# A change to a kernel

A Trainium2 kernel in raw Bass. Each change is traced through the code before it is run; then its result is given, and at the end why.

## The inputs

From the reference program:

~~~python
D_MODEL = 1024
BATCH = 1
SEQ = 1024
DEPTH = 1
DEC_BATCH = 8
DEC_SEQ = 8
PAST_LEN = 2048
PAGE_SIZE = 128
HEAD_DIM = 64
A_WIDTH = D_MODEL // 2
N_HEADS_A = A_WIDTH // HEAD_DIM
IDX_HEADS = 4
IDX_DIM = 64
IDX_SCALE = (IDX_HEADS * IDX_DIM) ** -0.5
ATT_SCALE = HEAD_DIM ** -0.5
TOPK_MAX = 256
Q_BLOCK = 128
REL_BUCKETS = 32
REL_MAX_DIST = 128
HEAD_B = 64
B_WIDTH = D_MODEL // 2
N_HEADS_B = B_WIDTH // HEAD_B
D_DECAY = 64
D_AAA = 64
D_GATE = 128
GN_EPS = 64e-5
D_FF = 4 * D_MODEL
RMS_EPS = 1e-6
RWKV_SPLIT = (B_WIDTH, D_DECAY, B_WIDTH, B_WIDTH, D_AAA, D_GATE)
RWKV_COLS = 3 * B_WIDTH + D_DECAY + D_AAA + D_GATE
RWKV_OFF = 3 * A_WIDTH + IDX_HEADS * IDX_DIM + IDX_DIM + IDX_HEADS
SPLIT_SIZES = (A_WIDTH, A_WIDTH, A_WIDTH, IDX_HEADS * IDX_DIM, IDX_DIM, IDX_HEADS, RWKV_COLS, D_MODEL, D_MODEL)
N_COLS = RWKV_OFF + RWKV_COLS + 2 * D_MODEL
kernel_name = 'hybrid_dsa_rwkv7_gated_step'
~~~

The reference program's inputs, by name, type and shape:

~~~text
x_prompt: float32 [1, 1024, 1024]
x_sample: float32 [8, 8, 1024]
cache_k: float32 [160, 128, 8, 64]
cache_v: float32 [160, 128, 8, 64]
cache_idx_k: float32 [160, 128, 64]
state_wkv: float32 [8, 8, 64, 64]
state_shift: float32 [8, 1024]
page_table: int32 [8, 16]
rel_bias: float32 [32, 8]
norm_mix: float32 [1024]
w_in: float32 [1024, 5700]
rwkv_mu: float32 [1792]
rwkv_w0: float32 [512]
rwkv_w2: float32 [64, 512]
rwkv_a0: float32 [512]
rwkv_a2: float32 [64, 512]
rwkv_g2: float32 [128, 512]
rwkv_k_k: float32 [512]
rwkv_k_a: float32 [512]
rwkv_r_k: float32 [8, 64]
rwkv_ln_w: float32 [512]
rwkv_ln_b: float32 [512]
w_branch_a: float32 [512, 1024]
w_branch_b: float32 [512, 1024]
w_out: float32 [1024, 1024]
norm_mlp: float32 [1024]
w_mlp_in: float32 [1024, 4096]
w_mlp_out: float32 [4096, 1024]
norm_final: float32 [1024]
~~~

## The kernel

This version passes the check below. Parts that the changes do not touch are left out, as marked.

~~~python
import itertools
from contextlib import ExitStack
import concourse.bass as bass
import numpy as np
from concourse import mybir
F32 = mybir.dt.float32
BF16 = mybir.dt.bfloat16
I32 = mybir.dt.int32
ALU = mybir.AluOpType
ACT = mybir.ActivationFunctionType
AX = mybir.AxisListType
ds = bass.ds
D = 1024
KO = D // 128
TP = 1024
NB, ST = 8, 8
TS = NB * ST
NT = TP + TS
NTX = NT + NB
PAST, PAGE = 2048, 128
NPG = PAST // PAGE
HA, DH = 8, 64
HP = HA // 2
# ... lines 24 to 28 left out
W_RW = 1860
W_R, W_WD, W_RK, W_RV, W_AD, W_GD = (W_RW + o for o in (0, 512, 576, 1088, 1600, 1664))
W_GA, W_GB = 3652, 4676
B_QI, B_KI, B_R, B_RK, B_RV, B_LO, B_GD, B_Q, B_K, B_V, NBLK = 0, 2, 3, 7, 11, 15, 16, 17, 21, 25, 29
# ... lines 33 to 43 left out
    def sb(self, name, shape, dt=F32, stack=None):
        return (stack or self.stack).enter_context(self.nc.sbuf_tensor(self._name(name), shape, dt))
    def ps(self, name, shape, stack):
        return stack.enter_context(self.nc.psum_tensor(self._name(name), shape, F32))
    def sem(self, name):
        self.sems.append(self.counts.enter_context(self.nc.semaphore(self._name(name))))
        return self.sems[-1]
# ... lines 51 to 56 left out
                def _(sp):
                    for s in self.sems:
                        sp.sem_clear(s)
    def dram(self, name, shape, dt=F32):
        return self.nc.dram_tensor(name, shape, dt, kind="Internal").ap()
class Chain:
    def __init__(self, eng, sem):
        self.eng, self.sem, self.n, self.seen = eng, sem, 0, 0
    def mark(self, ins):
        self.n += 1
        ins.then_inc(self.sem, 1)
# ... lines 68 to 71 left out
    def done(self, ins):
        self.mark(ins)
        self.wait()
# ... lines 75 to 86 left out
        def _(pool):
            nc.gpsimd.memset(p.ident[:, :], 0.0).then_inc(s, 1)
            nc.gpsimd.memset(p.halves[:, :], 0.0).then_inc(s, 1)
            nc.gpsimd.memset(p.ones[:, :], 1.0).then_inc(s, 1)
            pool.wait_ge(s, 3)
            nc.gpsimd.affine_select(out=p.ident[:, :], in_=p.ident[:, :], compare_op=ALU.not_equal, fill=1.0,
                                    base=0, pattern=[[-1, 128]], channel_multiplier=1).then_inc(s, 1)
            pool.wait_ge(s, 4)
            nc.gpsimd.memset(p.halves[0:64, 0:64], 1.0).then_inc(s, 1)
            pool.wait_ge(s, 5)
            nc.gpsimd.memset(p.halves[64:128, 64:128], 1.0).then_inc(s, 1)
            pool.wait_ge(s, 6)
def settle(p, eng, name):
    eng.sem_inc(p.settled[name])
def load_x(nc, p, x_prompt, x_sample, state_shift):
# ... lines 102 to 105 left out
    turned, kept = p.sem("x_turned"), p.sem("xT_kept")
# ... lines 107 to 109 left out
    xs = x_sample.rearrange("b t d -> (b t) d")
    with own, nc.Block() as block:
# ... lines 112 to 147 left out
        def evacuate(eng, copy, half):
            def one(n, b, rows):
                eng.wait_ge(turned, n + 1)
                src = ps[:, b, half, :].rearrange("p (k t) -> p k t", k=4)[:, :, 0:rows]
# ... lines 152 to 157 left out
        def _(act):
            evacuate(act, nc.scalar.copy, 0)
        @block.vector
        def _(dve):
            evacuate(dve, nc.vector.tensor_copy, 1)
def norm_t(nc, p, x, gain, out=None):
# ... lines 164 to 170 left out
    g_in, squared, summed, rooted, chain = (p.sem(n) for n in ("gain_in", "squared", "summed", "rooted", "norm_chain"))
    with own, nc.Block() as block:
        @block.sync
        def _(sp):
            with nc.allow_non_contiguous_dma(reason="one gain per channel"):
                sp.dma_start(g[:, :], gain.rearrange("(k p) -> p k", p=128)).then_inc(g_in, 16)
        @block.gpsimd
        def _(pool):
            nc.gpsimd.memset(eps[:, :], 1e-6).then_inc(g_in, 1)
# ... lines 180 to 194 left out
        def _(pe):
            n = 0
            for c, (t0, w) in enumerate(CH):
                for k in range(KO):
                    pe.wait_ge(squared, n + 1)
                    nc.tensor.matmul(ps[:, c, 0:w], p.ones[:, :], sq[:, n % 4, 0:w], start=(k == 0),
                                     stop=(k == KO - 1)).then_inc(summed, 1)
                    n += 1
        @block.vector
        def _(dve):
            chain_ = Chain(dve, chain)
            dve.wait_ge(g_in, 17)
            for c, (t0, w) in enumerate(CH):
                dve.wait_ge(rooted, c + 1)
                chain_.done(nc.vector.reciprocal(rs[:, c, 0:w], rs[:, c, 0:w]))
                for k in range(KO):
                    chain_.mark(nc.vector.scalar_tensor_tensor(
                        out=out[:, k, t0:t0 + w], in0=x[:, k, t0:t0 + w], scalar=g[:, k:k + 1],
                        in1=rs[:, c, 0:w], op0=ALU.mult, op1=ALU.mult))
            chain_.wait()
NI = TP // 128
SEARCHED = [i for i in range(NI) if (i + 1) * 128 > TOPK]
S_OFF = {i: sum((j + 1) * 128 for j in SEARCHED if j < i) for i in SEARCHED}
S_ALL = sum((i + 1) * 128 for i in SEARCHED)
M_OFF = [sum((j + 1) * 128 for j in range(i)) for i in range(NI + 1)]
NKS = PAST + TS
def causal_masks(nc, p, stack):
# ... lines 222 to 224 left out
    with nc.Block() as block:
        @block.gpsimd
        def _(pool):
# ... lines 228 to 233 left out
            nc.gpsimd.affine_select(out=v, in_=v, compare_op=ALU.is_ge, fill=NEG, base=0,
                                    pattern=[[-ST, NB], [-1, ST]], channel_multiplier=1).then_inc(s, 1)
            pool.wait_ge(s, 4)
            nc.gpsimd.affine_select(out=v, in_=v, compare_op=ALU.is_ge, fill=NEG, base=ST - 1,
# ... lines 238 to 244 stand in the diff
    SLOTS, RING = 4, 4
    w = sb("w_pr", [128, SLOTS, KO * 128])
    stage = sb("stage_pr", [128, 2, NTX])
    qi, kw = sb("qi", [128, 2, NTX]), sb("kw", [68, NTX])
    ki = sb("ki", [128, NT])
    rel = sb("relu_dots", [128, RING, 512])
    pt = sb("page_ids", [1, NB * NPG], I32)
    pages = sb("idx_pages", [128, NB, NPG * 64])
    kt = sb("idx_keys_T", [128, 2, TP])
    qw = sb("qi_and_weights", [128, 2 * IH, TS])
# ... lines 255 to 278 stand in the diff
    page_in = [[p.sem(f"ps_page_in{b}_{by}") for by in ("sp", "act")] for b in range(NB)]
# ... lines 280 to 288 stand in the diff
    NU = len(units)
    tiles = [(j, 128, p.sc[:, S_OFF[i]:S_OFF[i] + (i + 1) * 128]) for j, i in enumerate(SEARCHED)]
# ... lines 291 to 297 stand in the diff
            .then_inc(page_in[b][by], 16)
    with own, nc.Block() as block:
        @block.sync
        def _(sp):
            def weights():
                for n, (parts, _, _) in enumerate(blocks):
# ... lines 304 to 306 left out
                    for c0, src in parts:
                        dst = w[:, n % SLOTS, :].rearrange("p (k c) -> p k c", k=KO)[:, :, c0:c0 + src.shape[1]]
                        sp.dma_start(dst, src.rearrange("(k p) c -> p k c", p=128)).then_inc(w_ready[n % SLOTS], 16)
            def key_pages():
# ... lines 311 to 317 stand in the diff
                sp.dma_start(pt[:, :], page_table.rearrange("b (o g) -> o (b g)", o=1)).then_inc(S["pt_in"], 16)
# ... lines 319 to 324 stand in the diff
                sp.dma_start(shift_sample, last[1:1 + NB, :]).then_inc(S["last_out"], 16)
                yield 18.0
                sp.wait_ge(S["kw_stored"], 16)
                for e in range(2):
                    sp.dma_start(ki[64 * e:64 * e + 64, :], p.proj[B_KI, 0:64, 0:NT]).then_inc(S["ki_in"], 16)
# ... lines 330 to 335 left out
                sp.dma_start(p.bias_d.rearrange("h p m -> p h m"), eb[:, :, :]).then_inc(S["nb_kept"], 16)
                yield NEW + 1.0
                sp.wait_ge(S["q_stored"], 32)
                for h in range(IH):
                    for e in range(2):
                        src = p.proj[B_QI + h // 2, 64 * (h % 2):64 * (h % 2) + 64, TP:NT]
# ... lines 342 to 347 stand in the diff
            sp.wait_ge(S["s_mask"], 1)
            for h in range(2):
                sp.dma_start(p.msk_d[:, h * ST:h * ST + ST, :], msk[:, :]).then_inc(S["m_kept"], 16)
            sp.wait_ge(S["m_kept"], 32)
            sp.wait_ge(S["h_kept"], 16)
# ... lines 353 to 358 stand in the diff
            def project():
                loads = [0] * SLOTS
                for n, (parts, width, _) in enumerate(blocks):
                    loads[n % SLOTS] += len(parts)
                    wk = w[:, n % SLOTS, :].rearrange("p (k c) -> p k c", k=KO)
                    for c, (t0, m) in enumerate(CHX):
                        q = 3 * n + c
                        for half in range(2):
# ... lines 367 to 369 left out
                            if half == 0 and q >= 2:
                                pe.wait_ge(S["kept"], q - 1)
# ... lines 372 to 416 left out
            def turn_pages(b, half):
# ... lines 418 to 422 left out
                else:
                    pe.wait_ge(S["kt_made"], 2 * b + half - 1)
# ... lines 425 to 428 left out
            def dots_past(b):
                s = b % 2
                pe.wait_ge(S["kt_made"], 2 * b + 2)
                pe.wait_ge(S["staged"], b + 1)
                if b >= 2:
                    pe.wait_ge(S["weighed"], 2 * b - 2)
                for g in range(NPG):
                    r0 = 64 * (g % 2)
                    o = s * 256 + (g // 2) * 32
                    ins = MM(B[:, 2 + g % 2, o:o + 32], kt[r0:r0 + 64, s, (g // 2) * 128:(g // 2) * 128 + 128],
# ... lines 439 to 452 stand in the diff
                        pe.wait_ge(S["scores_kept"], q - 1)
# ... lines 454 to 457 left out
            weave(project(), bias(), turn_last(), turn_kw(), dots_new(), past())
        @block.scalar
# ... lines 460 to 466 stand in the diff
                        act.wait_ge(S["made"], q + 1)
                        if n == 0:
# ... lines 469 to 479 stand in the diff
            def keep_last():
                yield 10.5
                act.wait_ge(S["last_turned"], 1)
                nc.scalar.copy(last[:, :], B[0:1 + NB, 2:4, :].rearrange("p a c -> p (a c)")).then_inc(S["last_kept"], 1)
            def key_pages():
                yield 0.0
                act.wait_ge(S["pt_in"], 16)
                for n, (b, g) in enumerate((b, g) for b in range(NB) for g in BY_ACT):
                    yield 1.2 * n
                    load_page(act, b, g, 1)
            def relu():
# ... lines 491 to 496 stand in the diff
                    nc.scalar.activation(rel[0:m, u % RING, 0:n], B[0:m, u % RING, 0:n], ACT.Relu).then_inc(S["relued"], 1)
# ... lines 498 to 511 stand in the diff
            ch = Chain(dve, S["chain"])
            ch.mark(V.memset(cnt[:, :], 0.0))
            ch.mark(V.memset(zeros[:, :], 0.0))
            ch.mark(V.memset(p.lo[TS:128, nj - 1:nj], 0.0))
            ch.done(V.memset(p.hi[TS:128, nj - 1:nj], 0.0))
            V.memset(eb[:, :, NE:NW], 0.0).then_inc(S["nb_sub"], 1)
# ... lines 518 to 524 left out
            for g in range(3):
# ... lines 526 to 528 left out
                src = B[0:r, g % 2, 0:a * 128].rearrange("p (a c) -> p a c", a=a)[:, :, 0:68]
                V.tensor_copy(kn[0:r, 4 * g:4 * g + a, :], src).then_inc(S["kw_rows"], 1)
# ... lines 531 to 570 left out
                V.tensor_copy(p.ss[0:TS, q * 512:q * 512 + 512], B[0:TS, 4 + q % 2, :]).then_inc(S["scores_kept"], 1)
# ... lines 572 to 597 left out
            for i in range(NI):
                if i not in SEARCHED:
# ... lines 600 to 606 stand in the diff
                ch.mark(nc.vector.scalar_tensor_tensor(out=t, in0=x, scalar=p.lo[0:m, j:j + 1], in1=a,
                                                       op0=ALU.is_gt, op1=ALU.subtract))
# ... lines 609 to 614 left out
                out = msk[:, :] if i is None else p.mask[:, M_OFF[i]:M_OFF[i + 1]]
# ... lines 616 to 621 stand in the diff
VECS = ("w0", "a0", "k_k", "k_a", "r_k", "ln_w", "ln_b", "mu_r", "mu_k", "mu_v")
CK = 64
NC = TP // CK
LV = 5
def rwkv_constants():
# ... lines 627 to 634 left out
    half = lambda m: np.concatenate([m[0:64, 0:64], m[0:64, 0:64]], 0)
# ... lines 636 to 651 left out
def rwkv(nc, p, a, wkv_prompt, wkv_sample, const_d):
    own = ExitStack()
    w_in = a["w_in"]
    def sb(name, shape, dt=F32):
        return p.sb(name, shape, dt, stack=own)
    _, at = rwkv_constants()
    cst = sb("rwkv_const", [128, max(e for _, e in at.values())])
    def const(n):
# ... lines 660 to 669 stand in the diff
    lw, av, c, c2 = (sb(n, [128, NT]) for n in ("log_decay", "a_rate", "cum", "cum_before"))
    e1, e2, e3 = c, c2, lw
    kk, nrm, kn = (sb(n, [128, NT]) for n in ("kk", "kk_norm", "k_new"))
    bon, y = sb("bonus", [128, NT]), dif[2]
# ... lines 674 to 704 left out
    GB, TB, AVB, WXB, EB, SB, YB = 0, 1, 2, 3, 4, 6, 7
# ... lines 706 to 708 left out
    ROUND = {
# ... lines 710 to 716 left out
        "s_kept": NC - 1, "y1_made": 2, "y1_kept": 2, "so_made": 1, "so_kept": 1,
# ... lines 718 to 724 stand in the diff
    HS = [slice(64 * h, 64 * h + 64) for h in range(2)]
    Q = [slice(32 * q, 32 * q + 32) for q in range(4)]
    CROSS = ((0, 0), (1, 1), (0, 1), (1, 0))
    def mix_parts(x, d):
        xs_, ds_ = x[:, TP:NT].rearrange("p (b t) -> p b t", b=NB), d[:, TP:NT].rearrange("p (b t) -> p b t", b=NB)
        return [(d[:, 1:TP], x[:, 0:TP - 1], x[:, 1:TP]), (ds_[:, :, 1:ST], xs_[:, :, 0:ST - 1], xs_[:, :, 1:ST]),
                (ds_[:, :, 0], x[:, NT:NTX], xs_[:, :, 0])]
    def state(c_):
        return nf[:, 0, :] if c_ == 1 else st[:, c_, :]
# ... lines 734 to 754 stand in the diff
                    sp.wait_ge(S["bon_done"], i * 3)
                    sp.wait_ge(S["turned"], i * NI)
                    sp.wait_ge(S["s_turned"], i)
                for dst, blk, n in ((raw[1], B_RK, "raw_k"), (raw[0], B_R, "raw_r"), (raw[2], B_RV, "raw_v")):
                    sp.dma_start(dst[:, :], p.proj[blk + i]).then_inc(S[n], 16)
            def load_states(i):
                if i:
                    sp.wait_ge(S["out_s"], i * 32)
                for h in range(2):
# ... lines 764 to 769 stand in the diff
                    load_raw(i + 1)
# ... lines 771 to 785 left out
        def _(pool):
            ch = Chain(pool, S["pool"])
            ch.done(nc.gpsimd.memset(eps_gn[:, :], 64e-5))
            ch.done(nc.gpsimd.memset(xw[:, :, :], 0.0))
            for i in range(HP):
                if i:
                    pool.wait_ge(S["round_made"], i)
                for x_, d, n in ((raw[0], dif[0], "raw_r"), (raw[2], dif[2], "raw_v")):
                    pool.wait_ge(S[n], i * 16 + 16)
                    for o, i0, i1 in mix_parts(x_, d):
                        nc.gpsimd.tensor_tensor(o, i0, i1, ALU.subtract).then_inc(S["pool_dif"], 1)
                    nc.gpsimd.tensor_scalar(d[:, 0:1], x_[:, 0:1], -1.0, None, ALU.mult).then_inc(S["pool_dif"], 1)
        @block.tensor
        def _(pe):
            MM = nc.tensor.matmul
            steps = iter([(n, k) for n in range(NU) for k in range(KO)])
            def gate(count):
                for n, k in itertools.islice(steps, count):
                    w = CH[n // (2 * KO)][1]
                    if k == 0:
                        pe.wait_ge(gate_w[n % 2], 16 * (n // 2) + 16)
                        if n % (2 * KO) == 0:
                            pe.wait_ge(S["h_in"], 16 * (n // (2 * KO)) + 16)
                        if n:
                            pe.wait_ge(S["gate_kept"], n)
                    ins = MM(B[:, GB, 0:w], gw[:, n % 2, k, :], hc[:, k, 0:w], start=(k == 0), stop=(k == KO - 1))
                    if k == KO - 1:
                        ins.then_inc(S["gate_made"], 1)
            def prelude(i):
# ... lines 815 to 831 left out
                gate(16)
                pe.wait_ge(S["act_sa"], i * 6 + 6)
                pe.wait_ge(S["rk_made"], i + 1)
# ... lines 835 to 841 stand in the diff
                for t in (2 * g, 2 * g + 1):
# ... lines 843 to 1041 left out
            def normalise(i):
# ... lines 1043 to 1054 left out
                for c_, (t0, w) in enumerate(CH):
# ... lines 1056 to 1065 stand in the diff
                for g in range(4):
                    products(i, g)
                for l in range(LV):
                    for L in range(2):
                        level_p(i, L, l)
                    if l < 2:
# ... lines 1072 to 1083 stand in the diff
                    last_x(i, L)
# ... lines 1085 to 1102 left out
                for step in range(4, 9):
# ... lines 1104 to 1107 left out
                    if step < 8:
                        gate(2)
                normalise(i)
# ... lines 1111 to 1120 stand in the diff
                act.dma_start(gw[:, n % 2, :, :], w_in[:, col:col + 128].rearrange("(k p) c -> p k c", p=128))\
                    .then_inc(gate_w[n % 2], 16)
            def load_h(c_):
                t0, w = CH[c_]
                act.dma_start(hc[:, :, 0:w], p.h_d[:, :, t0:t0 + w].rearrange("k p t -> p k t")).then_inc(S["h_in"], 16)
            def keep_gate(n):
                c_, m = divmod(n, 2 * KO)
                t0, w = CH[c_]
                act.wait_ge(S["gate_made"], n + 1)
# ... lines 1130 to 1133 left out
                nc.scalar.activation(gr[:, n % 2, 0:w], B[:, GB, 0:w], ACT.Sigmoid).then_inc(S["gate_kept"], 1)
# ... lines 1135 to 1138 left out
            def prelude(i):
# ... lines 1140 to 1157 left out
                keep_gate(12 * i + 1)
                act.wait_ge(S["c_ready"], i + 1)
                nc.scalar.activation(f[:, :], fa[:, :], ACT.Exp).then_inc(S["act_exp"], 1)
                nc.scalar.activation(e2[:, :], c2[:, :], ACT.Exp).then_inc(S["act_exp"], 1)
# ... lines 1162 to 1168 stand in the diff
                if t >= 4:
# ... lines 1170 to 1176 left out
            def keep_values(i, g):
                act.wait_ge(S["av_made"], i * 4 + g + 1)
                src = B[:, AVB, (g % 2) * 256:(g % 2) * 256 + 256].rearrange("p (j c) -> p j c", j=4)
                nc.scalar.copy(wa[:, g % 2, :, 0:64], src).then_inc(S["av_kept"], 1)
# ... lines 1181 to 1200 left out
            def keep_y(i, g):
                act.wait_ge(S["rp_kept"], i * 4 + g + 1)
                dst = y[:, g * 256:g * 256 + 256].rearrange("p (t e c) -> p e t c", t=2, e=2)
                src = B[:, EB:EB + 2, 384:512].rearrange("p e (t c) -> p e t c", t=2)
                nc.scalar.copy(dst, src).then_inc(S["y0_kept"], 1)
# ... lines 1206 to 1209 left out
            for i in range(HP):
# ... lines 1211 to 1220 stand in the diff
                    assemble(i, L)
# ... lines 1222 to 1242 left out
                nc.scalar.copy(y[:, TP:NT], B[:, 5, 0:TS]).then_inc(S["s_yk"], 1)
# ... lines 1244 to 1256 left out
            keep_gate(NU - 1)
            for b in range(2):
                act.wait_ge(gate_out[b], 16 * (NU // 2))
        @block.vector
# ... lines 1261 to 1267 stand in the diff
                ch.done(V.tensor_scalar(d[:, 0:1], x[:, 0:1], -1.0, None, ALU.mult))
                return V.scalar_tensor_tensor(out=x[:, 0:NT], in0=d[:, :], scalar=mu, in1=x[:, 0:NT], op0=ALU.mult,
                                              op1=ALU.add)
            def prelude(i):
# ... lines 1272 to 1276 left out
                ch.mark(V.scalar_tensor_tensor(out=r, in0=dif[0][:, :], scalar=vs[:, 7:8], in1=r, op0=ALU.mult,
                                               op1=ALU.add))
                ch.mark(V.scalar_tensor_tensor(out=v, in0=dif[2][:, :], scalar=vs[:, 9:10], in1=v, op0=ALU.mult,
# ... lines 1280 to 1285 stand in the diff
                ch.done(V.tensor_tensor(cp, cp, mm[:, :].rearrange("p (t o) -> p t o", o=1)
                                        .to_broadcast([128, NC, CK]), ALU.subtract))
                ch.mark(V.tensor_tensor(fa[:, 0:NC - 1], cp[:, 0:NC - 1, CK - 1], mm[:, 1:NC], ALU.add))
                ch.mark(V.tensor_copy(fa[:, NC - 1:NC], c[:, TP - 1:TP]))
                ch.mark(V.tensor_copy(fa[:, NC:NC + NB], c[:, TP + ST - 1:NT:ST]))
                ch.done(V.tensor_tensor(c2[:, :], c[:, :], lw[:, :], ALU.subtract))
                dve.sem_inc(S["c_ready"])
# ... lines 1293 to 1377 left out
            def sample(i, step):
# ... lines 1379 to 1427 left out
                elif step == 7:
# ... lines 1429 to 1435 left out
                    V.tensor_tensor(y[:, TP:NT], y[:, TP:NT], B[:, 4, 0:TS], ALU.add).then_inc(S["s_ya"], 1)
            def normalise(i):
# ... lines 1438 to 1450 left out
                for c_, (t0, w) in enumerate(CH):
# ... lines 1452 to 1464 stand in the diff
                    keep_products(i, g)
# ... lines 1466 to 1488 left out
BUCKETS, MAX_DIST = 32, 128
NE, NW = 383, 384
SCALE = DH ** -0.5
def bucket_one_hot():
# ... lines 1493 to 1496 left out
    one = (np.arange(BUCKETS)[:, None] == b[None, :]).astype(np.float32)
    return np.ascontiguousarray(one[:, ::-1])
def weave(*streams):
    ahead = [[next(s), n, s] for n, s in enumerate(streams)]
    while ahead:
        first = min(ahead)
        try:
            first[0] = next(first[2])
        except StopIteration:
            ahead.remove(first)
# ... lines 1507 to 1509 left out
def attention(nc, p, k_prompt, v_prompt, k_sample, v_sample, cache_k, cache_v, page_table):
    own = ExitStack()
    def sb(name, shape, dt=F32):
        return p.sb(name, shape, dt, stack=own)
# ... lines 1514 to 1537 left out
    T = p.ps("turn_ps", [128, 512], own)
# ... lines 1539 to 1542 left out
    OS, BK = M[:, 0:128], M[:, 128:256]
# ... lines 1544 to 1547 left out
    number = {t: n for n, t in enumerate(turns)}
# ... lines 1549 to 1554 left out
    S = {n: p.sem("at_" + n) for n in names}
    k_in = [p.sem(f"at_k_in{j}") for j in range(2)]
    v_in = [p.sem(f"at_v_in{j}") for j in range(NQ)]
    HS = [slice(64 * h, 64 * h + 64) for h in range(2)]
# ... lines 1559 to 1870 left out
            def keep_keys():
                for J in range(NB * NQ):
                    b, j = divmod(J, NQ)
                    for c in (1, 3):
                        yield b + 0.2 * j + 0.05 * c + 0.001
                        act.wait_ge(S["k_turned"], J * HP + c + 1)
                        if J >= 2:
                            act.wait_ge(S["scored"], J - 1)
                        nc.scalar.copy(ktb[:, J % 2, c, :], KT[:, 1, :]).then_inc(S["kt_act"], 1)
# ... lines 1880 to 1940 left out
                V.tensor_scalar(ng[:, s:s + 1], mx[:, h, 0:1], last, -1.0, ALU.max, ALU.mult).then_inc(S["kept"], 1)
# ... lines 1942 to 1973 left out
            def keep_keys():
                for J in range(NB * NQ):
                    b, j = divmod(J, NQ)
                    for c in (0, 2):
                        yield b + 0.2 * j + 0.05 * c + 0.001
                        dve.wait_ge(S["k_turned"], J * HP + c + 1)
                        if J >= 2:
                            dve.wait_ge(S["scored"], J - 1)
                        V.tensor_copy(ktb[:, J % 2, c, :], KT[:, 0, :]).then_inc(S["kt_dve"], 1)
# ... lines 1983 to 2041 left out
                        V.tensor_copy(p.att_t[HS[h], :, TP + b * ST:TP + b * ST + ST], src).then_inc(S["done"], 1)
# ... lines 2043 to 2045 left out
class Halves:
    SLOTS, SUMS = 3, 2
# ... lines 2048 to 2057 left out
        self.w_in = [p.sem(f"w_in_{tag}{s}") for s in range(self.SLOTS)]
        self.made, self.by_act, self.by_dve = (p.sem(f"{n}_{tag}") for n in ("made", "kept_act", "kept_dve"))
        self.summed = p.sem("summed_" + tag)
        self.chain = p.sem("chain_" + tag)
# ... lines 2062 to 2066 left out
        keep = self.kinds[u] == "keep"
# ... lines 2068 to 2084 left out
        V = self.nc.vector
# ... lines 2086 to 2091 left out
    def multiply(self, pe, u, right, before=None):
# ... lines 2093 to 2119 left out
        top, low = rows
# ... lines 2121 to 2138 left out
def merge_and_mlp(nc, p, x1, w_a, w_b, w_out, gain, w_1, w_2):
    own = ExitStack()
    H2, R, LO, HI = KO // 2, FF // D, slice(0, 544), slice(544, 1088)
    A, BR, OUT, ML = 0, H2, 2 * H2, 3 * H2
# ... lines 2143 to 2148 left out
    rw_t, gate = hm[:, 0:HP, :], hm[:, HP:KO, :]
# ... lines 2150 to 2165 left out
    gate_in = [p.sem(f"mm_gate_in{n}") for n in range(2)]
    with own, nc.Block() as block:
# ... lines 2168 to 2197 left out
        def _(pool):
            nc.gpsimd.memset(eps[:, :], 1e-6).then_inc(eps_set, 1)
            nc.gpsimd.memset(rs[:, :], 0.0).then_inc(eps_set, 1)
# ... lines 2201 to 2277 left out
        def _(dve):
# ... lines 2279 to 2331 left out
            for j in range(H2):
                u, top, low = OUT + j, hm[:, j, :], hm[:, j + H2, :]
# ... lines 2334 to 2353 left out
            for r in range(R):
                for j in range(H2):
                    u = ML + r * KO + j
                    top, low = rows = (hid[:, j, :], hid[:, j + H2, :])
# ... lines 2358 to 2385 left out
def norm_rows_out(nc, p, x, gain, y_prompt, y_sample):
# ... lines 2387 to 2393 left out
    gain_in, eps_set, turned, squared, rooted, chain, kept = (
# ... lines 2395 to 2400 left out
    with own, nc.Block() as block:
        @block.gpsimd
        def _(pool):
            nc.gpsimd.memset(eps[:, :], 1e-6).then_inc(eps_set, 1)
        @block.tensor
        def _(pe):
            for n in range(N):
                if n >= 4:
                    pe.wait_ge(kept, n - 3)
                for k in range(KO):
                    ins = nc.tensor.transpose(ps[0:W[n], n % 4, k * 128:k * 128 + 128],
                                              x[:, k, n * 128:n * 128 + W[n]], p.ident[:, :])
                ins.then_inc(turned, 1)
# ... lines 2414 to 2428 left out
        def _(dve):
            ch = Chain(dve, chain)
            dve.wait_ge(gain_in, 16)
            for n in range(N):
                dve.wait_ge(rooted, n + 1)
                ch.done(nc.vector.reciprocal(rv[0:W[n], n:n + 1], rt[0:W[n], n:n + 1]))
                if n >= 4:
                    dve.wait_ge(out[n % 4], 16 * (n // 4))
                nc.vector.scalar_tensor_tensor(out=rows[0:W[n], n % 4, :], in0=ps[0:W[n], n % 4, :],
                                               scalar=rv[0:W[n], n:n + 1], in1=gain_rows[0:W[n], :], op0=ALU.mult,
                                               op1=ALU.mult).then_inc(kept, 1)
        @block.sync
        def _(sp):
            sp.dma_start(gain_rows[:, :], bass.AP(gain.tensor, 0, [[0, 128], [1, D]])).then_inc(gain_in, 16)
            for n in range(N):
                sp.wait_ge(kept, n + 1)
                dst = yp[n * 128:n * 128 + 128, :] if n < NI else ys
                sp.dma_start(dst, rows[0:W[n], n % 4, :]).then_inc(out[n % 4], 16)
            for s in range(4):
                sp.wait_ge(out[s], 16 * len(range(s, N, 4)))
def hybrid_step(nc, a, o, const_d, one_hot):
    stack = ExitStack()
    p = Prog(nc, stack)
    p.proj = p.dram("proj_T", (NBLK, 128, NTX))
# ... lines 2453 to 2457 left out
    p.msk_d = p.dram("mask_of_sample", (NB, 2 * ST, NKS), BF16)
# ... lines 2459 to 2464 stand in the diff
            p.sc = p.sb("scores", [128, S_ALL], stack=first)
            p.ss = p.sb("scores_sample", [TS, NKS], stack=first)
            p.lo = p.sb("lower_end", [128, len(SEARCHED) + 1], stack=first)
            p.hi = p.sb("upper_end", [128, len(SEARCHED) + 1], stack=first)
            p.stage(causal_masks, first)
# ... lines 2470 to 2476 stand in the diff
            p.near = p.sb("near", [128, HA, 256], stack=seen)
            p.near_k = p.sb("near_of_sample", [128, 128 + ST], stack=seen)
            p.stage(attention, o["k_prompt"], o["v_prompt"], o["k_sample"], o["v_sample"], a["cache_k"], a["cache_v"],
                    a["page_table"])
# ... lines 2481 to 2511 left out
~~~

## The check

Each version is built for the chip and then run in the instruction-level simulator with its race detector on. The run must end, and the outputs must be finite and agree with the reference within bounds. A version can fail by a data race, a semaphore race, a deadlock, NaN or inf, wrong values, a read of memory that it has not written, or a refusal by the build. The simulator fills memory that was never written with NaN and refuses most reads of bytes that still belong to an earlier tile. The race detector takes semaphore waits and drains, with what follows from them, as order. Queue order serves between TensorE's matmuls and transposes, except in the row-tile case below; on another engine it does not order a compute instruction's write after an earlier compute instruction's read, whatever the distance. It also counts as data races, when nothing orders them, two engines on one PSUM bank and 32-partition quadrant, reads included; two matmuls from different row tiles of one tiling mode into one bank and quadrant; and two Pool instructions in which different Q7 cores both read or both write the same 16 partitions, the cores being counted from each operand's start partition. A wait on an engine's compute instruction covers its earlier compute instructions. Most reads of SBUF or PSUM bytes last written under another tensor's name are refused, padding included.

## Change 1, to the kernel above

~~~diff
--- before.py
+++ after.py
@@ -238,7 +238,7 @@
                                     pattern=[[ST, NB], [0, ST]], channel_multiplier=-1).then_inc(s, 1)
             pool.wait_ge(s, 5)
 def project_score_select(nc, p, w_in, rel_bias, one_hot, idxk_prompt, idxk_sample, cache_idx_k, page_table, shift_prompt,
-                         shift_sample):
+                         shift_sample, a):
     own = ExitStack()
     def sb(name, shape, dt=F32):
         return p.sb(name, shape, dt, stack=own)
@@ -255,24 +255,25 @@
     qws = sb("qi_and_weights_of_batch", [128, 2, 2 * IH * ST])
     wd = sb("weighed_dots", [128, 2, NPG * IH * ST])
     sct = sb("scores_T", [128, NPG, TS])
-    last = sb("last_rows", [1 + NB, D])
+    last = rel.rearrange("p a c -> p (a c)")[0:1 + NB, 0:D]
+    low, gd, mul = sb("lora_in", [128, NTX]), sb("gate_in", [128, NTX]), sb("mu_lora", [128, 2])
     nj = len(SEARCHED) + 1
     mid, cnt = sb("mid", [128, nj]), sb("count", [128, nj])
     up, down = sb("is_lower_end", [128, nj], I32), sb("is_upper_end", [128, nj], I32)
-    above = sb("above", [128, NKS])
     flat = pages.rearrange("p b c -> p (b c)")
-    ties, rank = flat[:, 0:NKS], flat[:, NKS:2 * NKS]
+    above, ties, rank = (flat[:, n * NKS:n * NKS + NKS] for n in range(3))
     zeros = sb("zeros", [128, 1])
     msk = sb("sample_mask", [TS, NKS], BF16)
     oh, rb = sb("one_hot", [BUCKETS, NE]), sb("rel_bias_sb", [BUCKETS, HA])
     rbb = sb("rel_bias_wide", [BUCKETS, HA, 128])
     eb = sb("bias_by_distance", [128, HA, NW])
+    dif = eb.rearrange("p h m -> p (h m)")[:, 0:NT]
     B = p.ps("first_banks", [128, 8, 512], own)
     kn = p.kw_rows
     names = ("made", "kept", "kw_stored", "q_stored", "ki_in", "qw_in", "pt_in", "last_turned", "last_kept", "last_out",
              "h_kept", "nb_in", "nb_wide", "nb_made", "nb_sub", "nb_kept", "kw_turned", "kw_rows", "idxk_out", "dotted",
              "relued", "added", "pages_turned", "kt_made", "staged", "past_dotted", "weighed", "summed", "backed",
-             "scores_kept", "chain", "s_mask", "m_kept")
+             "scores_kept", "chain", "s_mask", "m_kept", "vec_in", "pool", "mixed", "bent", "lora_kept")
     S = {n: p.sem("ps_" + n) for n in names}
     w_ready = [p.sem(f"ps_w_in{s}") for s in range(SLOTS)]
     stored = [p.sem(f"ps_stored{s}") for s in range(2)]
@@ -280,9 +281,9 @@
     def col(c, n=128):
         return [(0, w_in[:, c:c + n])]
     blocks = [(col(W_KI, 68), 68, B_KI)] + [(col(W_QI + 128 * j), 128, B_QI + j) for j in range(2)]
+    blocks += [([(0, w_in[:, W_WD:W_WD + 64]), (64, w_in[:, W_AD:W_AD + 64])], 128, B_LO), (col(W_GD), 128, B_GD)]
     for c, b in ((W_R, B_R), (W_RK, B_RK), (W_RV, B_RV), (W_Q, B_Q), (W_K, B_K), (W_V, B_V)):
         blocks += [(col(c + 128 * j), 128, b + j) for j in range(4)]
-    blocks += [(col(W_GD), 128, B_GD), ([(0, w_in[:, W_WD:W_WD + 64]), (64, w_in[:, W_AD:W_AD + 64])], 128, B_LO)]
     NBK = len(blocks)
     units = [(i, h, c, min(512, (i + 1) * 128 - c)) for i in SEARCHED for h in range(IH)
              for c in range(0, (i + 1) * 128, 512)] + [(NI, h, 0, TS) for h in range(IH)]
@@ -291,7 +292,7 @@
     tiles.append((nj - 1, TS, p.ss[0:TS, :]))
     BY_ACT = [g for g in range(NPG) if g % 3 == 2]
     BY_SP = [g for g in range(NPG) if g % 3 != 2]
-    CHUNK, NEW, ITEM, PASTS, BATCH = 4.9, 46.0, 0.75, 84.0, 5.0
+    CHUNK, NEW, ITEM, PASTS, BATCH = 4.9, 46.0, 0.5, 68.0, 1.3
     def load_page(eng, b, g, by):
         page = eng.value_load(pt[0:1, b * NPG + g:b * NPG + g + 1], min_val=0, max_val=cache_idx_k.shape[0] - 1)
         eng.dma_start(pages[:, b, g * 64:g * 64 + 64], cache_idx_k[ds(page, 1), :, :].rearrange("a p d -> (a p) d"))\
@@ -311,7 +312,7 @@
                 yield 0.0
                 sp.wait_ge(S["pt_in"], 16)
                 for n, (b, g) in enumerate((b, g) for b in range(NB) for g in BY_SP):
-                    yield 1.1 * n
+                    yield 0.7 * n
                     load_page(sp, b, g, 0)
             def once():
                 yield -2.0
@@ -319,6 +320,11 @@
                 yield -0.5
                 sp.dma_start(oh[:, :], one_hot).then_inc(S["nb_in"], 16)
                 sp.dma_start(rb[:, :], rel_bias).then_inc(S["nb_in"], 16)
+                mu = a["rwkv_mu"]
+                with nc.allow_non_contiguous_dma(reason="one number per channel"):
+                    sp.dma_start(mul[0:64, 0:1], mu[512:576].rearrange("(p o) -> p o", o=1)).then_inc(S["vec_in"], 16)
+                    sp.dma_start(mul[64:128, 0:1], mu[1600:1664].rearrange("(p o) -> p o", o=1)).then_inc(S["vec_in"], 16)
+                    sp.dma_start(mul[:, 1:2], mu[1664:1792].rearrange("(p o) -> p o", o=1)).then_inc(S["vec_in"], 16)
                 yield 12.0
                 sp.wait_ge(S["last_kept"], 1)
                 sp.dma_start(shift_prompt, last[0:1, :]).then_inc(S["last_out"], 16)
@@ -342,6 +348,13 @@
                         sp.dma_start(qw[64 * e:64 * e + 64, h, :], src).then_inc(S["qw_in"], 16)
                     src = p.proj[B_KI, 64 + h:65 + h, TP:NT].to_broadcast([128, TS])
                     sp.dma_start(qw[:, IH + h, :], src).then_inc(S["qw_in"], 16)
+                yield PASTS + 1.0
+                mu = a["rwkv_mu"]
+                with nc.allow_non_contiguous_dma(reason="one number per channel"):
+                    for n, src in enumerate((a["rwkv_w0"], a["rwkv_a0"], a["rwkv_k_k"], a["rwkv_k_a"],
+                                             a["rwkv_r_k"].rearrange("h d -> (h d)"), a["rwkv_ln_w"], a["rwkv_ln_b"],
+                                             mu[0:512], mu[576:1088], mu[1088:1600])):
+                        sp.dma_start(p.vec[:, :, n], src.rearrange("(c p) -> p c", p=128)).then_inc(S["vec_in"], 16)
                 yield PASTS + NB * BATCH + 20.0
                 sp.dma_start(p.h_d.rearrange("k p t -> p k t"), p.hT[:, :, 0:NT]).then_inc(S["h_kept"], 16)
             weave(once(), weights(), key_pages())
@@ -353,6 +366,24 @@
             sp.wait_ge(S["nb_kept"], 16)
             sp.wait_ge(S["idxk_out"], 32)
             sp.wait_ge(S["last_out"], 32)
+        @block.gpsimd
+        def _(pool):
+            G = nc.gpsimd
+            ch = Chain(pool, S["pool"])
+            pool.wait_ge(S["vec_in"], 16 * 3)
+            pool.wait_ge(S["nb_kept"], 16)
+            for n, x in enumerate((low, gd)):
+                pool.wait_ge(S["kept"], 3 * (4 + n))
+                xs, ds_ = (t[:, TP:NT].rearrange("p (b t) -> p b t", b=NB) for t in (x, dif))
+                ch.mark(G.tensor_tensor(dif[:, 1:TP], x[:, 0:TP - 1], x[:, 1:TP], ALU.subtract))
+                ch.mark(G.tensor_tensor(ds_[:, :, 1:ST], xs[:, :, 0:ST - 1], xs[:, :, 1:ST], ALU.subtract))
+                ch.mark(G.tensor_tensor(ds_[:, :, 0], x[:, NT:NTX], xs[:, :, 0], ALU.subtract))
+                ch.done(G.tensor_scalar(dif[:, 0:1], x[:, 0:1], -1.0, None, ALU.mult))
+                ch.done(G.tensor_scalar(dif[:, :], dif[:, :], mul[:, n:n + 1], None, ALU.mult))
+                G.tensor_tensor(x[:, 0:NT], x[:, 0:NT], dif[:, :], ALU.add).then_inc(S["mixed"], 1)
+                pool.wait_ge(S["mixed"], n + 1)
+            pool.wait_ge(S["vec_in"], 16 * 13)
+            ch.done(G.tensor_scalar(p.vec[:, :, 10], p.vec[:, :, 3], -1.0, 1.0, ALU.mult, ALU.add))
         @block.tensor
         def _(pe):
             MM = nc.tensor.matmul
@@ -439,14 +470,15 @@
                              qws[r0:r0 + 64, s, 0:32], start=True, stop=True)
                 ins.then_inc(S["past_dotted"], 1)
             def past():
-                for b in range(NB):
-                    for half in range(2):
-                        yield PASTS + BATCH * b + 1.2 * half
+                for b in range(NB + 1):
+                    for half in range(2 if b < NB else 0):
+                        yield PASTS + BATCH * b + 0.2 * half
                         turn_pages(b, half)
-                    yield PASTS + BATCH * b + 3.0
-                    dots_past(b)
+                    if b:
+                        yield PASTS + BATCH * b + 0.6
+                        dots_past(b - 1)
                 for q in range(NPG // 4):
-                    yield PASTS + BATCH * NB + 4.0 + 2.0 * q
+                    yield PASTS + BATCH * NB + 2.0 + 0.5 * q
                     if q == 0:
                         pe.wait_ge(S["summed"], 2 * NB)
                     if q >= 2:
@@ -460,7 +492,7 @@
         def _(act):
             def keep():
                 for n, (_, width, blk) in enumerate(blocks):
-                    m_ = n - 3
+                    m_ = n - 5
                     for c, (t0, m) in enumerate(CHX):
                         q = 3 * n + c
                         yield CHUNK * (q + 1) + 0.05
@@ -469,11 +501,15 @@
                             dst = kw[:, :]
                         elif n < 3:
                             dst = qi[:, n - 1, :]
+                        elif n < 5:
+                            dst = (low, gd)[n - 3][:, :]
                         else:
                             dst = stage[:, m_ % 2, :]
                             if c == 0 and m_ >= 2:
                                 act.wait_ge(stored[m_ % 2], 16 * (m_ // 2))
                         nc.scalar.copy(dst[:, t0:t0 + m], B[0:width, 6 + q % 2, 0:m]).then_inc(S["kept"], 1)
+                    if n in (3, 4):
+                        continue
                     act.wait_ge(S["kept"], 3 * n + 3)
                     sem = S["kw_stored"] if n == 0 else S["q_stored"] if n < 3 else stored[m_ % 2]
                     act.dma_start(p.proj[blk, 0:width, :], dst).then_inc(sem, 16)
@@ -491,6 +527,8 @@
                 for u, (i, h, c, n) in enumerate(units):
                     yield NEW + ITEM * u + 0.3
                     act.wait_ge(S["dotted"], u + 1)
+                    if u == 0:
+                        act.wait_ge(S["last_out"], 32)
                     if u >= RING:
                         act.wait_ge(S["added"], u - RING + 1)
                     m = 128 if i < NI else TS
@@ -498,14 +536,22 @@
             def keep_keys():
                 for b in range(NB):
                     for half in range(2):
-                        yield PASTS + BATCH * b + 1.2 * half + 0.6
+                        yield PASTS + BATCH * b + 0.2 * half + 0.1
                         act.wait_ge(S["pages_turned"], 2 * b + half + 1)
                         if b >= 2:
                             act.wait_ge(S["past_dotted"], b - 1)
                         nc.scalar.copy(kt[:, b % 2, half * 512:half * 512 + 512], B[:, half, :]).then_inc(S["kt_made"], 1)
-            weave(keep(), keep_last(), key_pages(), relu(), keep_keys())
+            def bend():
+                for n, (x, func) in enumerate(((low[0:64, 0:NT], ACT.Tanh), (gd[:, 0:NT], ACT.Sigmoid))):
+                    yield PASTS + NB * BATCH + 30.0 + 10.0 * n
+                    act.wait_ge(S["mixed"], n + 1)
+                    nc.scalar.activation(x, x, func).then_inc(S["bent"], 1)
+                    act.wait_ge(S["bent"], n + 1)
+                    act.dma_start(p.proj[(B_LO, B_GD)[n]], (low, gd)[n][:, :]).then_inc(S["lora_kept"], 16)
+            weave(keep(), keep_last(), key_pages(), relu(), keep_keys(), bend())
             for s in range(2):
-                act.wait_ge(stored[s], 16 * ((NBK - 3) // 2))
+                act.wait_ge(stored[s], 16 * ((NBK - 5) // 2))
+            act.wait_ge(S["lora_kept"], 32)
         @block.vector
         def _(dve):
             V = nc.vector
@@ -600,7 +646,7 @@
                     if i:
                         ch.mark(nc.vector.memset(p.mask[:, M_OFF[i]:M_OFF[i] + i * 128], 0.0))
                     ch.mark(nc.vector.tensor_copy(p.mask[:, M_OFF[i] + i * 128:M_OFF[i + 1]], p.neg_p[:, :]))
-            for j, m, x in tiles:
+            for j, m, x in tiles[-1:] + tiles[:-1]:
                 n = x.shape[1]
                 a, t, r, c = above[0:m, 0:n], ties[0:m, 0:n], rank[0:m, 0:n], cnt[0:m, j:j + 1]
                 ch.done(nc.vector.tensor_scalar(a, x, p.hi[0:m, j:j + 1], 0.0, ALU.is_gt, ALU.add, accum_out=c))
@@ -616,6 +662,7 @@
                 ins = nc.vector.tensor_scalar(out, a, 1.0, -NEG, ALU.subtract, ALU.mult)
                 if i is None:
                     ins.then_inc(S["s_mask"], 1)
+                    dve.wait_ge(S["s_mask"], 1)
                 else:
                     ch.done(ins)
 RD = -float(np.exp(-0.5))
@@ -660,10 +707,9 @@
         return cst[:, at[n][0]:at[n][1]]
     low = sb("lora_in", [128, NTX])
     gd = sb("gate_in", [128, NTX])
-    mul = sb("mu_lora", [128, 2])
     w2a2 = sb("w2_a2", [128, 512])
     g2 = sb("g2", [128, 512])
-    vec = sb("vectors", [128, HP, len(VECS) + 1])
+    vec = p.vec
     raw = [sb(f"raw_{n}", [128, NTX]) for n in "rkv"]
     dif = [sb(f"prev_minus_{n}", [128, NT]) for n in "rkv"]
     r, k, v = (x[:, 0:NT] for x in raw)
@@ -718,7 +764,7 @@
         "s_turned": 1, "s_rows": 1, "s_am": 1, "s_ak": 1, "s_pm": 2, "s_pk": 2, "s_xm": 2, "s_xk": 2,
         "ss_turned": 1, "ss_kept": 1, "s_gm": 1, "s_gk": 1, "s_um": 1, "s_uk": 1, "s_uvm": 1, "s_sm": 1, "s_ym": 1,
         "s_yk": 1, "s_ya": 1, "s_sk": 1, "s_ot": 1, "s_ok": 2}
-    S = {n: p.sem("rw_" + n) for n in (*ROUND, "once_in", "lora_act", "lora_dve", "pool", "dve", "h_in", "gate_made",
+    S = {n: p.sem("rw_" + n) for n in (*ROUND, "once_in", "lora_in", "pool", "dve", "h_in", "gate_made",
                                        "gate_kept")}
     gate_w = [p.sem(f"rw_gate_w{b}") for b in range(2)]
     gate_out = [p.sem(f"rw_gate_out{b}") for b in range(2)]
@@ -734,21 +780,9 @@
     with own, nc.Block() as block:
         @block.sync
         def _(sp):
-            sp.dma_start(cst[:, :], const_d).then_inc(S["once_in"], 16)
-            sp.dma_start(low[:, :], p.proj[B_LO]).then_inc(S["once_in"], 16)
-            sp.dma_start(gd[:, :], p.proj[B_GD]).then_inc(S["once_in"], 16)
-            sp.dma_start(w2a2[0:64, :], a["rwkv_w2"]).then_inc(S["once_in"], 16)
-            sp.dma_start(w2a2[64:128, :], a["rwkv_a2"]).then_inc(S["once_in"], 16)
-            sp.dma_start(g2[:, :], a["rwkv_g2"]).then_inc(S["once_in"], 16)
-            mu = a["rwkv_mu"]
-            with nc.allow_non_contiguous_dma(reason="one number per channel"):
-                for n, src in enumerate((a["rwkv_w0"], a["rwkv_a0"], a["rwkv_k_k"], a["rwkv_k_a"],
-                                         a["rwkv_r_k"].rearrange("h d -> (h d)"), a["rwkv_ln_w"], a["rwkv_ln_b"],
-                                         mu[0:512], mu[576:1088], mu[1088:1600])):
-                    sp.dma_start(vec[:, :, n], src.rearrange("(c p) -> p c", p=128)).then_inc(S["once_in"], 16)
-                sp.dma_start(mul[0:64, 0:1], mu[512:576].rearrange("(p o) -> p o", o=1)).then_inc(S["once_in"], 16)
-                sp.dma_start(mul[64:128, 0:1], mu[1600:1664].rearrange("(p o) -> p o", o=1)).then_inc(S["once_in"], 16)
-                sp.dma_start(mul[:, 1:2], mu[1664:1792].rearrange("(p o) -> p o", o=1)).then_inc(S["once_in"], 16)
+            sp.dma_start(low[:, :], p.proj[B_LO]).then_inc(S["lora_in"], 16)
+            sp.dma_start(w2a2[0:64, :], a["rwkv_w2"]).then_inc(S["lora_in"], 16)
+            sp.dma_start(w2a2[64:128, :], a["rwkv_a2"]).then_inc(S["lora_in"], 16)
             def load_raw(i):
                 if i:
                     sp.wait_ge(S["tilde"], i)
@@ -764,6 +798,9 @@
                     src = a["state_wkv"][:, 2 * i + h, :, :].rearrange("b v k -> v b k")
                     sp.dma_start(sn[:, :, h * 64:h * 64 + 64], src).then_inc(S["state_in"], 16)
             load_raw(0)
+            sp.dma_start(cst[:, :], const_d).then_inc(S["once_in"], 16)
+            sp.dma_start(gd[:, :], p.proj[B_GD]).then_inc(S["once_in"], 16)
+            sp.dma_start(g2[:, :], a["rwkv_g2"]).then_inc(S["once_in"], 16)
             load_states(0)
             for i in range(HP):
                 if i + 1 < HP:
@@ -835,7 +872,7 @@
                 for c_, (t0, w) in enumerate(CH):
                     MM(B[:, HI + c_, 0:w], p.halves[:, :], bon[:, t0:t0 + w], start=True, stop=True)\
                         .then_inc(S["pe_bon"], 1)
-                gate(24)
+                gate(16)
             def products(i, g):
                 if g >= 2:
                     pe.wait_ge(S["a_kept"], i * 8 + 2 * (g - 2) + 2)
@@ -1056,10 +1093,11 @@
                     MM(B[:, HI + c_, 0:w], g2[:, i * 128:i * 128 + 128], gd[:, t0:t0 + w], start=True, stop=True)\
                         .then_inc(S["pe_g"], 1)
                 gate(4)
-            pe.wait_ge(S["lora_act"], 2)
-            pe.wait_ge(S["lora_dve"], 4)
+            pe.wait_ge(S["lora_in"], 16 * 3)
             for i in range(HP):
                 prelude(i)
+                if i == 0:
+                    pe.wait_ge(S["once_in"], 16 * 3)
                 pe.wait_ge(S["tilde"], i + 1)
                 pe.wait_ge(S["bon_done"], i * 3 + 3)
                 pe.wait_ge(S["act_nrm"], i * 3 + 3)
@@ -1072,12 +1110,12 @@
                         turn(i, 2 * l)
                     elif l < 4:
                         weigh_values(i, l - 2)
-                    gate(2)
+                    gate(3 if l < 4 else 2)
                     for L in range(2):
                         level_x(i, L, l)
                     if l < 2:
                         turn(i, 2 * l + 1)
-                    gate(1 if l < 4 else 2)
+                    gate(2)
                 for L in range(2):
                     last_p(i, L)
                 for L in range(2):
@@ -1111,10 +1149,6 @@
             gate(8)
         @block.scalar
         def _(act):
-            act.wait_ge(S["lora_dve"], 2)
-            nc.scalar.activation(low[0:64, 0:NT], low[0:64, 0:NT], ACT.Tanh).then_inc(S["lora_act"], 1)
-            act.wait_ge(S["lora_dve"], 4)
-            nc.scalar.activation(gd[:, 0:NT], gd[:, 0:NT], ACT.Sigmoid).then_inc(S["lora_act"], 1)
             def load_gate(n):
                 m = n % (2 * KO)
                 col = W_GA + m * 128 if m < KO else W_GB + (m - KO) * 128
@@ -1162,7 +1196,7 @@
                 nc.scalar.activation(e3[:, :], c[:, :], ACT.Exp, scale=-1.0).then_inc(S["act_exp"], 1)
                 act.wait_ge(S["act_exp"], i * 4 + 3)
                 nc.scalar.activation(e1[:, :], c[:, :], ACT.Exp).then_inc(S["act_exp"], 1)
-                for n in range(2, 6):
+                for n in range(2, 5):
                     keep_gate(12 * i + n)
             def keep_rows(i, t):
                 act.wait_ge(S["turned"], i * NI + t + 1)
@@ -1211,10 +1245,11 @@
                 prelude(i)
                 for t in range(4):
                     keep_rows(i, t)
-                keep_gate(12 * i + 6)
+                keep_gate(12 * i + 5)
                 for g in range(2):
                     keep_values(i, g)
-                keep_gate(12 * i + 7)
+                for n in range(6, 8):
+                    keep_gate(12 * i + n)
                 for L in range(2):
                     keep_last_p(i, L)
                 for L in range(2):
@@ -1261,7 +1296,6 @@
         def _(dve):
             V = nc.vector
             ch = Chain(dve, S["dve"])
-            dve.wait_ge(S["once_in"], 19 * 16)
             def mix(x, d, mu):
                 for o, i0, i1 in mix_parts(x, d):
                     ch.mark(V.tensor_tensor(o, i0, i1, ALU.subtract))
@@ -1280,6 +1314,8 @@
                                                op1=ALU.add))
                 dve.wait_ge(S["act_sa"], i * 6 + 3)
                 ch.done(V.tensor_scalar(lw[:, :], lw[:, :], RD, None, ALU.mult))
+                if i == 0:
+                    dve.wait_ge(S["once_in"], 16 * 3)
                 ch.done(V.tensor_tensor_scan(c[:, :], const("reset"), lw[:, :], 0.0, ALU.mult, ALU.add))
                 cp = c[:, 0:TP].rearrange("p (t s) -> p t s", s=CK)
                 ch.done(V.tensor_copy(mm[:, :], cp[:, :, CK // 2 - 1]))
@@ -1452,13 +1488,6 @@
                     dve.wait_ge(S["pe_g"], i * 3 + (3 if c_ == 0 else c_ + 1))
                     ins = V.tensor_tensor(kn[:, t0:t0 + w], y[:, t0:t0 + w], B[:, HI + c_, 0:w], ALU.mult)
                 ins.then_inc(S["round_made"], 1)
-            mix(low, dif[1], mul[:, 0:1]).then_inc(S["lora_dve"], 1)
-            dve.wait_ge(S["lora_dve"], 1)
-            dve.sem_inc(S["lora_dve"])
-            mix(gd, dif[1], mul[:, 1:2]).then_inc(S["lora_dve"], 1)
-            ch.done(V.tensor_scalar(vec[:, :, 10], vec[:, :, 3], -1.0, 1.0, ALU.mult, ALU.add))
-            dve.wait_ge(S["lora_dve"], 3)
-            dve.sem_inc(S["lora_dve"])
             for i in range(HP):
                 prelude(i)
                 for g in range(4):
@@ -2459,6 +2488,7 @@
     with stack:
         p.stage(constants)
         p.mask = p.sb("mask", [128, M_OFF[-1]], BF16)
+        p.vec = p.sb("vectors", [128, HP, len(VECS) + 1])
         with ExitStack() as first:
             p.hT = p.sb("hT", [128, KO, NTX], stack=first)
             p.kw_rows = p.sb("kw_rows", [128, NI + 1, 68], stack=first)
@@ -2470,7 +2500,7 @@
             p.stage(load_x, a["x_prompt"], a["x_sample"], a["state_shift"])
             p.stage(norm_t, p.hT, a["norm_mix"])
             p.stage(project_score_select, a["w_in"], a["rel_bias"], one_hot, o["idxk_prompt"], o["idxk_sample"],
-                    a["cache_idx_k"], a["page_table"], o["shift_prompt"], o["shift_sample"])
+                    a["cache_idx_k"], a["page_table"], o["shift_prompt"], o["shift_sample"], a)
         p.stage(rwkv, a, o["wkv_prompt"], o["wkv_sample"], const_d)
         p.att_t = p.sb("att_T", [128, HP, NT])
         with ExitStack() as seen:
~~~

### Trace

1. Hunks in order.
   - `project_score_select` gains `a`.
   - `last` becomes a view of `rel`. `low`, `gd`, `mul` are new. `above` moves into `pages`. `dif` is a view of `eb`. New semaphores are `vec_in`, `pool`, `mixed`, `bent`, `lora_kept`.
   - The LO and GD blocks move to n=3,4.
   - Pacing constants change.
   - SP gets three `mul` DMAs and later ten `p.vec` DMAs, all on `vec_in`.
   - A Pool body mixes `low` and `gd`, then writes `p.vec[:, :, 10]`.
   - PE `past` runs `dots_past(b - 1)` behind `turn_pages(b)`.
   - ACT `keep` uses `n - 5`, skips the store for n=3,4, `relu` waits `last_out`, and `bend` is added.
   - DVE selects the sample tile first and waits `s_mask`.
   - `rwkv` drops its vector loads and lora mixing, splits `lora_in` from `once_in`, and redistributes `gate` and `keep_gate`.
   - `hybrid_step` allocates `p.vec` outside `first`.

2. `last` over `rel`. `rel` has 4*512 columns, and `last` takes partitions 0..8, columns 0..1023, which is ring slots 0 and 1. ACT writes `last` at 10.5 and SP reads it in two DMAs to `last_out`. Could relu u=0 or u=1 overwrite it early? `if u == 0: act.wait_ge(S["last_out"], 32)` stands before the first relu, and 32 is the whole count of that semaphore. SP's two stores wait only on `last_kept`, so there is no cycle.

3. `above`, `ties`, `rank` in `flat`. NKS=2112, three make 6336, and `pages` holds 8*1024=8192 columns. Are the pages still wanted by PE transposes when DVE writes `above`? The printed selection follows the scores, which depend on every `turn_pages`. The search that also uses `above` is left out, so its first write cannot be checked here.

4. Blocks and stores. LO is n=3 and its copies are q=9,10,11, so `kept` reaches 12. GD is n=4, giving 15. Pool waits `3 * (4 + n)`, which is 12 then 15, and only ACT's copies increment `kept`. NBK=29, so staged blocks are 5..28, 24 of them, twelve per slot; the end wait 16*((29-5)//2)=192 agrees. Two-part LO loads are counted by `loads[n % SLOTS] += len(parts)`.

5. Pool operands. `low`, `gd` and `dif` all start at partition 0, so each Q7 core stays on its own 16 partitions, and no PSUM is touched. `dif` needs 1088 of `eb`'s 3072 columns; Pool waits `nb_kept`, 16, the single DMA that reads `eb`. The three subtractions and the first-column multiply write disjoint columns and are closed by `ch.done`. The multiply by `mul` is closed by `ch.done`, the add by the wait on `mixed`, and only then is `dif` rewritten for n=1. These dependencies hold.

6. `mul` and `vec_in`. Who guarantees that `mul` has landed? The wait is `pool.wait_ge(S["vec_in"], 16 * 3)`. The increments are three DMAs at -0.5 in `once`, into `mul[0:64, 0:1]`, `mul[64:128, 0:1]`, `mul[:, 1:2]`, each adding 16, total 48. Then, after `yield PASTS + 1.0` in the same SP program, ten more DMAs into `p.vec[:, :, n]` add 16 each to the same semaphore, total 208.
   - Does anything on SP hold those ten until the first three have landed? The printed waits of `once` in between concern `last_kept`, `kw_stored` and `q_stored`, which ACT's copies and DMAs feed. Neither the `mul` DMAs nor Pool feeds any of those.
   - Could Pool's progress hold SP? Pool increments `pool` and `mixed`, and the printed SP lines wait on neither. `mixed` reaches ACT only in `bend`, at 68+10.4+30=108.4, long after 69.
   - Does queue order help? By the Trainium skill's DMA page, completion is not FIFO per issuing engine, and with two DMAs in flight on one semaphore a threshold can be met by the later one's engine completions while the earlier data is missing.
   - If nothing in the left-out lines orders the ten behind the three, 48 can be made of, say, 32 from two `mul` DMAs and 16 from the first `p.vec` DMA. Pool's wait would then pass with `mul[:, 1:2]` still in flight. The `yield` numbers only order issue; they are no synchronisation.
   - Pool may also reach the wait after everything is issued, since nothing ties its execution to SP's. In that case too the wait has several sets of increments that satisfy it, if nothing orders the ten behind the three.

7. Is the second wait, `16 * 13`, sound? It is the full total, 3+10, so it covers every vector DMA, and `p.vec[:, :, 3]` is complete before column 10 is made. Only the partial wait is in doubt. The `rwkv` hunk contrasts: `lora_in` has three DMAs and waits 48, `once_in` has three and waits 48, both full totals.

8. `bend`. ACT waits `mixed` n+1, applies Tanh to `low[0:64]` or Sigmoid to `gd`, waits `bent`, then stores. Partitions 64..127 of `low` are Pool's final values, covered by `mixed`; columns NT..NTX come from ACT's own copies, which Pool's `kept` wait covers. The end wait `lora_kept` 32 is the total of two stores.

9. PE `past`. For b=0 both halves are turned; at b=1 the halves of 1 are turned and `dots_past(0)` follows; at b=8 only `dots_past(7)`. ACT's `keep_keys` at b waits `past_dotted` b-1, supplied by `dots_past(b-2)`, which precedes `turn_pages(b)` on PE. No cycle appears. Units number 44, so dots_new's pacing ends by 46+0.5*43=67.5, before PASTS=68, and ACT's last relu (67.8) precedes its first key copy (68.1).

10. Gate counts. The prelude loses 8 steps; levels 0..3 now take 3+2 and level 4 2+2, 24 in place of 16. The round's total is unchanged. The ACT side moves one unit out of the prelude, `keep_gate(12 * i + 5)` after `keep_rows`, and 6 and 7 after `keep_values`. If the prelude now ends at 40 steps, as the old keeps up to 5 imply, unit 6 starts in level 1 after the last `turn`, and unit 7 in level 3 after `weigh_values(i, 1)`. ACT can therefore answer each `gate_kept` wait.

11. `rwkv` consumers. `vec` is complete before its block starts, PE waits `lora_in` before the preludes and `once_in` after the first, and DVE waits `once_in` before `const("reset")`. Earlier uses in left-out prelude lines cannot be seen.

12. Weighing. The view changes, the counts and the new program orders hold where printed. The likely fault is `vec_in`: a wait for 48 on a semaphore that ten later DMAs, which no printed line orders behind the first three, also increment. If so, it is there on every schedule as a missing order, whether or not the data happens to arrive first. A stale `mul` read would be its consequence, not an earlier failure. The forecast is a semaphore race at Pool's first wait.

Verdict before the run: it fails with a semaphore race (chance of passing: 10 in 100).

### Result

The version passed the check. It also gave the right result on a Trainium2 chip.

## Why change 1 passed

A near version failed with a data race:

~~~text
RaceCondition: Single-core race (core 0)
WRITE(idx_pages) without proper synchronization with prior op READ(idx_pages) which is DVE instruction #566, but this WRITE is only synchronized with DVE instructions through #565.
Prior Instruction I-4431 : DVE TensorScalarPtr wait:S[ps_chain]>=9 out=[dt.bfloat16@sample_mask_set:[[2112, 64], [1, 2112]]] in=[dt.float32@idx_pages_set:[[8192, 64], [1, 2112]], 1, 1000000000000000000000000000000] op0=AluOpType.subtract reverse0=False op1=AluOpType.mult reverse1=False apply_transpose=False is_tensor_scalar_addr=False is_scalar_tensor_tensor=False is_tensor_tensor_scan=False negate_second_output=False  update:S[ps_s_mask]++1
[cut]
~~~

From that version to this one:

~~~diff
--- before.py
+++ after.py
@@ -663,4 +663,5 @@
                 if i is None:
                     ins.then_inc(S["s_mask"], 1)
+                    dve.wait_ge(S["s_mask"], 1)
                 else:
                     ch.done(ins)
~~~

The place where the near version broke is the selection loop. `above` is now a slice of `pages`, and `for j, m, x in tiles[-1:] + tiles[:-1]` runs the sample tile first instead of last. Its closing `nc.vector.tensor_scalar(out, a, 1.0, -NEG, ALU.subtract, ALU.mult)` reads `above` and increments `s_mask`, not the chain. The next tile opens by writing into the same columns, `tensor_scalar(a, x, ...)`.

The check states that queue order off TensorE does not order a compute instruction's write after an earlier compute instruction's read, and that a wait on an engine's compute instruction covers its earlier compute instructions. `ch.done` waits only on the chain, so it stops short of that last read. `dve.wait_ge(S["s_mask"], 1)` covers it: the sample tile is the only incrementer printed, once.

The near version lacks exactly this line. Its message names the read: I-4431, `idx_pages`, 64 partitions by 2112, update `ps_s_mask`, DVE instruction #566, with the write synchronized only through #565. The write is not named; likely it is the next tile's first comparison.

In the kernel before the change the sample tile came last, so no later tile overwrote `above`.

The trace in hindsight. Step 12 and the verdict were wrong to forecast a semaphore race on `vec_in`, there on every schedule: the run reported no race. `pool.wait_ge(S["vec_in"], 16 * 3)` needs 48 of a final 208, and the ten later DMAs share that semaphore. The arithmetic is right, and so is the DMA page's warning. But step 12 took it for granted that the checker would report it. No printed line makes the three `mul` loads land before the ten, which are issued after `yield PASTS + 1.0` and the `q_stored` wait; why the checker accepts this is not settled by what is printed. The chip's right result shows only that run; nothing printed shows a schedule in which a late `mul` load is overtaken.

The deciding place got no step. Step 1 merely noted "waits `s_mask`", and step 3 asked only about pages and the first write of `above`. Following `a` from the sample tile into the next trip, with `ins.then_inc(S["s_mask"], 1)` outside the chain, would have shown the hazard and the line closing it.

To carry over. When loop trips are reordered over a shared scratch buffer on one engine other than TensorE, check that the last read of each trip is covered by a wait before the next trip writes, above all where that read increments a semaphore outside the chain.
